# A change to a kernel

A Trainium2 kernel in raw Bass. Each change is traced through the code before it is run; then its result is given, and at the end why.

## The inputs

From the reference program:

~~~python
D_MODEL = 1024
BATCH = 1
SEQ = 512
DEPTH = 1
HEAD_DIM = 64
N_MOBA_HEADS = 6
N_FOX_HEADS = 6
CONV_CH = 256
MOBA_W = N_MOBA_HEADS * HEAD_DIM
FOX_W = N_FOX_HEADS * HEAD_DIM
MIX_W = MOBA_W + FOX_W + CONV_CH
SPLIT_SIZES = [MOBA_W, MOBA_W, MOBA_W, FOX_W, FOX_W, FOX_W, N_FOX_HEADS, CONV_CH, CONV_CH, CONV_CH]
IN_W = int(sum(SPLIT_SIZES))
SPLIT_IDX = [int(v) for v in np.cumsum(SPLIT_SIZES)[:-1]]
MOBA_BLOCK = 256
MOBA_TOPK = 3
MOBA_Q_CHUNK = 32
FOX_Q_BLOCK = 128
CONV_WIDTH = 3
REL_BUCKETS = 32
REL_MAX_DIST = 128
D_FF = -(-8 * D_MODEL // (3 * 256)) * 256
RMS_EPS = 1e-6
kernel_name = "hybrid_moba_fox_shortconv_block"
_drawn_inputs = setup_inputs
def setup_inputs(seed: int = 0) -> dict:
    key = jax.random.key(seed)
    ks = jax.random.split(key, 14)
    f32 = jnp.float32
    nrm = lambda k, shape, s: (jax.random.normal(k, shape, f32) * s).astype(f32)
    return {
        "x": nrm(ks[0], (BATCH, SEQ, D_MODEL), 1.0),
        "w_in": nrm(ks[1], (DEPTH, D_MODEL, IN_W), D_MODEL ** -0.5),
        "b_f": 2.0 + nrm(ks[2], (DEPTH, N_FOX_HEADS), 0.1),
        "conv_w": nrm(ks[3], (DEPTH, CONV_WIDTH, CONV_CH), CONV_WIDTH ** -0.5),
        "w_out": nrm(ks[4], (DEPTH, MIX_W, D_MODEL), MIX_W ** -0.5),
        "rel_bias": nrm(ks[5], (REL_BUCKETS, N_MOBA_HEADS), 0.5),
        "g_pre_mix": 1.0 + nrm(ks[6], (DEPTH, D_MODEL), 0.05),
        "g_post_mix": 1.0 + nrm(ks[7], (DEPTH, D_MODEL), 0.05),
        "g_pre_ffn": 1.0 + nrm(ks[8], (DEPTH, D_MODEL), 0.05),
        "g_post_ffn": 1.0 + nrm(ks[9], (DEPTH, D_MODEL), 0.05),
        "w_gate": nrm(ks[10], (DEPTH, D_MODEL, D_FF), D_MODEL ** -0.5),
        "w_up": nrm(ks[11], (DEPTH, D_MODEL, D_FF), D_MODEL ** -0.5),
        "w_down": nrm(ks[12], (DEPTH, D_FF, D_MODEL), D_FF ** -0.5),
    }
def setup_inputs(seed=0):
    import zlib
    import numpy as np
    out = dict(_drawn_inputs(seed))
    spreads = {}
    factors = {'b_f': 18.787}
    for name, (base, spread) in spreads.items():
        noise = np.random.default_rng([zlib.crc32(name.encode()), seed]).standard_normal(out[name].shape)
        drawn = base * np.exp(spread * noise) if base else spread * noise
        out[name] = __import__('jax').numpy.asarray(drawn.astype(out[name].dtype))
    for name, factor in factors.items():
        out[name] = (out[name] * factor).astype(out[name].dtype)
    return out
~~~

## The kernel

This version passes the check below. Parts that the changes do not touch are left out, as marked.

~~~python
from contextlib import ExitStack
import concourse.bass as bass
from concourse import mybir
ALU = mybir.AluOpType
ACT = mybir.ActivationFunctionType
F32 = mybir.dt.float32
F32R = mybir.dt.float32r
BF16 = mybir.dt.bfloat16
P = 128
SEQ = 512
D = 1024
TT = SEQ // P
KT = D // P
DH = 64
N_MOBA = 6
N_FOX = 6
PAIRS = (N_MOBA + N_FOX) // 2
MOBA_PAIRS = N_MOBA // 2
CONV_CH = 256
D_FF = 2816
FT = D_FF // P
# ... lines 22 to 24 left out
SCALE = DH ** -0.5
MASKED = -1.0e30
BUCKETS = 32
REL = 640
LO_COL = 32
U_WOUT = 24
U_GU = U_WOUT + KT
# ... lines 32 to 39 stand in the diff
HALF = SEQ // 2
HK = KT // 2
# ... lines 42 to 47 left out
PROJ = (0, 1)
SBANK = (2, 3)
TBANK = (4, 5)
OBANK = 6
VTBANK = 7
# ... lines 53 to 59 stand in the diff
F_GROUP = 3
CONV_GROUP = group(PAIRS, 0)
GROUPS = CONV_GROUP + 6
WOUT_SLOT = ("ext0", 0, 1, 2, 3, "ext1", "ext2", "ext3")
def unit_group(u):
    return group(u // 3, u % 3)
def slot_groups(u):
    if u < U_WOUT:
        return unit_group(u - 4) + 1
    slot = WOUT_SLOT[u - U_WOUT]
# ... lines 70 to 88 left out
def hybrid_block(nc, x, w_in_units, w_f, b_f, conv_w, w_out, rel_bias, bucket_onehot, g_pre_mix, g_post_mix,
                 g_pre_ffn, g_post_ffn, w_gate_units, w_up_units, w_down, out):
    rel_rows = nc.dram_tensor("rel_rows", (N_MOBA, REL), F32, kind="Internal")
    cum_rows = nc.dram_tensor("cum_rows", (N_FOX, SEQ), F32, kind="Internal")
    x1_rows = nc.dram_tensor("x1_rows", (SEQ, D), F32, kind="Internal")
    with ExitStack() as ctx:
        def sem(name):
            return ctx.enter_context(nc.semaphore(name))
        base = (nc.sbuf_base + 63) // 64 * 64
        KB = 1024
        def at(name, offset, shape, dt=F32):
            return nc.alloc_sbuf_tensor_at(name, shape, dt, offset=base + offset)
        o = 0
        x_sb = at("x_sb", o, [P, TT, D])
        h2_f = [at(f"h2_f{t}", o + 4 * KB * t, [P, KT, P]) for t in range(TT)]; o += 16 * KB
        hn_hi = at("hn_hi", o, [P, KT, SEQ], F32R)
# ... lines 105 to 118 stand in the diff
        o += 32 * KB
        raw = [at(f"raw{n}", o + 4 * KB * n, [P, KT, P]) for n in range(RAW)]; o += 4 * KB * RAW
        w_hi = [at(f"w_hi{n}", o + 8 * KB * n, [P, KT, P], F32R) for n in range(4)]
        w_lo = [at(f"w_lo{n}", o + 8 * KB * n + 4 * KB, [P, KT, P], F32R) for n in range(4)]; o += 32 * KB
# ... lines 123 to 141 left out
        bias = at("bias", a + 62 * KB, [P, 2, 2, SEQ])
# ... lines 143 to 147 left out
        mix_y = at("mix_y", a + 16 * KB, [P, 2, D])
        g_post_mix_b = at("g_post_mix_b", a + 56 * KB, [P, D])
# ... lines 150 to 168 stand in the diff
        ident = at("ident", o, [P, P]); o += 512
        ident_b = at("ident_b", o, [P, P], BF16); o += 256
# ... lines 171 to 174 left out
        wf_hl = at("wf_hl", o, [P, KT, LO_COL + N_FOX], F32R); o += 1216
        eps = at("eps", o, [P, 1]); o += 32
# ... lines 177 to 184 stand in the diff
        row_sum = at("row_sum", o, [P, STEPS]); o += 192
        row_inv = at("row_inv", o, [P, STEPS]); o += 192
# ... lines 187 to 194 left out
        bank = ctx.enter_context(nc.psum_tensor("bank", [P, 8, SEQ], F32))
# ... lines 196 to 206 left out
        out_done = sem("out_done")
# ... lines 208 to 211 left out
        sq_done = sem("sq_done")
        std_done = sem("std_done")
# ... lines 214 to 218 left out
        hi_done = sem("hi_done")
        lo_done = sem("lo_done")
# ... lines 221 to 251 left out
        mix_normed = sem("mix_normed")
# ... lines 253 to 256 left out
        h2_lo = sem("h2_lo")
        gate_done = sem("gate_done")
# ... lines 259 to 268 stand in the diff
        y_done = sem("y_done")
        x1_out = [sem(f"x1_out{t}") for t in range(TT)]
        x1_back = sem("x1_back")
# ... lines 272 to 278 left out
        form_lo_done = sem("form_lo_done")
        prod = sem("prod")
        s1_done = sem("s1_done")
        post = sem("post")
# ... lines 283 to 290 stand in the diff
            return raw[u][:, :, :].rearrange("p (h k) n -> p h k n", h=2)
        def split_slot(u):
            if U_WOUT <= u < U_GU:
                slot = WOUT_SLOT[u - U_WOUT]
                if isinstance(slot, int):
                    return w_hi[slot], w_lo[slot]
# ... lines 297 to 304 stand in the diff
        def _(sp):
            def load(u, src, free_value=None):
                if free_value is not None:
                    sp.wait_ge(lo_done, free_value)
                sp.dma_start(raw[u % RAW][:, :, :], src).then_inc(raw_in[u % RAW], 16)
            def unit(w, n):
                return w[n].rearrange("p (k n) -> p k n", n=P)
            def rows(w, k):
                return w[P * k:P * (k + 1), :].rearrange("p (k n) -> p k n", n=P)
            for t in range(TT):
                sp.dma_start(x_sb[:, t, :], x[P * t:P * (t + 1), :]).then_inc(x_in[t], 16)
            load(0, unit(w_in_units, 0))
            sp.dma_start(g_mix_c[:, :], g_pre_mix).then_inc(small_in, 16)
            sp.dma_start(bf_c[:, :], b_f).then_inc(small_in, 16)
# ... lines 319 to 321 left out
            sp.dma_start(relb[0:BUCKETS, :], rel_bias).then_inc(tables_in, 16)
            sp.dma_start(onehot[:, :], bucket_onehot).then_inc(tables_in, 16)
            sp.dma_start(wf_raw[:, :, :], w_f).then_inc(wf_in, 16)
            for u in range(3, U_WOUT):
                load(u, unit(w_in_units, u), u - RAW + 1 if u >= RAW else None)
            for n, k in enumerate(WOUT_ORDER):
                load(U_WOUT + n, rows(w_out, k), U_WOUT + n - RAW + 1)
            for j in range(2 * PLAIN + 4):
                load(U_GU + j, unit((w_gate_units, w_up_units)[j % 2], j // 2), U_GU + j - RAW + 1)
            with sp.Fori(1, SP_PAIRS // 2) as i:
                for par in range(2):
                    sp.wait_ge(form_lo_done, i * 8 + 4 * (par - 1))
# ... lines 334 to 356 stand in the diff
            nc.gpsimd.memset(ident[:, :], 1.0).then_inc(consts_done, 1)
            nc.gpsimd.memset(ident_b[:, :], 1.0).then_inc(consts_done, 1)
# ... lines 359 to 373 left out
            def load_bias(p):
# ... lines 375 to 381 left out
                for h in range(2):
                    if p < MOBA_PAIRS:
                        src = bass.AP(rel_rows, (2 * p + h) * REL, [[1, P], [1, SEQ]])
                    else:
                        src = bass.AP(cum_rows, (2 * (p - MOBA_PAIRS) + h) * SEQ, [[0, P], [1, SEQ]])
# ... lines 387 to 405 left out
            def token_sums(c):
                first, second = h2_f[c], h2_f[c + 2]
# ... lines 408 to 418 left out
            def weight_sums(par, read):
# ... lines 420 to 422 left out
                a11 = gate[:, 0:HK, :]
                a21, a22 = up[:, 0:HK, :], up[:, HK:KT, :]
                nc.gpsimd.tensor_tensor(sum_f[:, 0, :, :], a21, a22, ALU.add).then_inc(form_sum, 1)
                nc.gpsimd.tensor_tensor(sum_f[:, 2, :, :], a11, a21, ALU.subtract).then_inc(form_sum, 1)
# ... lines 427 to 433 left out
            pool.wait_ge(form_lo_done, H3B + 1)
            weight_sums(1, raw_count(1))
            with pool.Fori(1, SP_PAIRS // 2) as i:
                for par in range(2):
                    pool.wait_ge(form_lo_done, i * 8 + (4 * par - 4 + H3B + 1))
# ... lines 439 to 447 stand in the diff
                hi, _ = split_slot(u)
                v = u if value is None else value
                act_e.wait_ge(raw_in[u % RAW], 16 * (v // RAW + 1) if value is None else value)
                nc.scalar.copy(hi[:, :, :], raw[u % RAW][:, :, :]).then_inc(hi_done, 1)
            def sum_squares(n, t, src, junk):
                nc.scalar.activation(junk, src, ACT.Square, accum_out=sumsq[:, n, t:t + 1]).then_inc(sq_done, 1)
                act_e.wait_ge(sq_done, norm_no(n, t))
                nc.scalar.activation(std[:, n, t:t + 1], sumsq[:, n, t:t + 1], ACT.Sqrt, bias=eps[:, :],
                                     scale=1.0 / D).then_inc(std_done, 1)
            nc.scalar.preload_act_table(ACT.Sqrt)
# ... lines 458 to 463 left out
            for k in range(KT):
                act_e.wait_ge(xT_done, k + 1)
                nc.scalar.activation(hn_hi[:, k, :], bank[:, XT_BANKS[k], :], ACT.Copy,
                                     scale=g_mix_c[:, k:k + 1]).then_inc(hn_hi_done, 1)
# ... lines 468 to 474 left out
            def evac_hi(G):
# ... lines 476 to 483 left out
                dst = (q_hl, k_hl)[j][p % 2]
                for h in range(2):
                    last = nc.scalar.activation(dst[0:DH, h, :], bank[DH * h:DH * (h + 1), PROJ[G % 2], :], ACT.Copy,
                                                scale=SCALE if j == 0 else 1.0)
# ... lines 488 to 565 left out
            def evac_h2(t):
                for b in range(2):
                    act_e.wait_ge(h2T_done, 2 * t + b + 1)
                    src = bank[:, TBANK[b], :].rearrange("p (k q) -> p k q", q=P)
# ... lines 570 to 572 left out
                    nc.scalar.copy(h2_f[t][:, 4 * b:4 * b + 4, :], src).then_inc(h2_f_done, 1)
            for t in range(TT):
                if t == TT - 1:
                    for n in range(2):
                        act_e.wait_ge(mix_unit_used, 4 + n)
                        split(U_GU + 2 + n)
# ... lines 579 to 582 left out
                sum_squares(SQ2, t, bank[:, b:b + 2, :].rearrange("p a n -> p (a n)"), mix_sq[:, :])
                act_e.wait_ge(x1_done, t + 1)
                sum_squares(SQ3, t, x_sb[:, t, :], mix_sq[:, :])
            evac_h2(TT - 1)
# ... lines 587 to 595 stand in the diff
                act_e.wait_ge(raw_in[2 * par], read)
                nc.scalar.copy(form_hi[par][:, A11:A12 + 1, :, :], halves_of(2 * par)).then_inc(form_hi_done, 1)
            def sum_hi(par, first, count):
                if first == S3:
                    act_e.wait_ge(form_sum, count)
                act_e.wait_ge(form_rest_sum, count - (first == S1))
                nc.scalar.copy(form_hi[par][:, first:first + 2, :, :], sum_f[:, first - S1:first - S1 + 2, :, :]
                               ).then_inc(form_hi_done, 1)
            def up_hi(par, read):
                act_e.wait_ge(raw_in[2 * par + 1], read)
                nc.scalar.copy(form_hi[par][:, A22, :, :], raw[2 * par + 1][:, HK:KT, :]).then_inc(form_hi_done, 1)
            def silu_second(q, par):
                act_e.wait_ge(post, q * 5 + (C12 + 1))
# ... lines 609 to 629 left out
            for n in (T2, T3, T1, T4):
                nc.scalar.copy(tok_hi[:, n, :, :], tok_f[:, n, :, :]).then_inc(tok_hi_done, 1)
            for f in range(PLAIN):
                silu(f, f)
            def turn(q, par):
                more = not isinstance(q, int) or q < LAST_Q
                if more:
                    if isinstance(q, int) and q == 0:
                        act_e.wait_ge(h2_lo, 2 * TT)
                        act_e.wait_ge(up_done, PLAIN)
# ... lines 640 to 656 stand in the diff
            with act_e.Fori(1, SP_PAIRS // 2 - 1) as i:
                for par in range(2):
                    turn(i * 2 + par, par)
# ... lines 660 to 710 stand in the diff
                dve.wait_ge(std_done, norm_no(n, t))
                nc.vector.reciprocal(rstd[:, n, t:t + 1], std[:, n, t:t + 1]).then_inc(rstd_done, 1)
                dve.wait_ge(rstd_done, norm_no(n, t))
            nc.vector.memset(relb[BUCKETS:BUCKETS + 1, :], MASKED).then_inc(after_set, 1)
            for t in range(TT):
                inverse_std(SQ1, t)
                nc.vector.tensor_scalar(xn[:, t, :], x_sb[:, t, :], rstd[:, SQ1, t:t + 1], None,
                                        ALU.mult).then_inc(xn_done, 1)
# ... lines 719 to 732 left out
            def conv_tail(G):
                c, m = divmod(G - CONV_GROUP, 3)
                src = bank[:, PROJ[G % 2], :]
# ... lines 736 to 924 left out
            def form_rest(q, par, part):
# ... lines 926 to 930 left out
                else:
                    first = S1 if part == H3A else S3
                    src, sl = sum_f[:, first - S1:first - S1 + 2, :, :], slice(first, first + 2)
# ... lines 934 to 952 left out
            def product_of(q, par):
                dve.wait_ge(post, q * 5 + (C21 + 1))
                dve.wait_ge(silu_done, q * 2 + (PLAIN + 2))
                dst = act[:, q + PLAIN, :] if isinstance(q, int) else \
                    act[:, bass.ds(q + PLAIN, 1), :].rearrange("p o n -> p (o n)")
                nc.vector.tensor_tensor(dst, up_sb[:, par, :], silu_g[:, par, :], ALU.mult).then_inc(act_done, 1)
            def sum_v6(q, par):
                dve.wait_ge(s1_done, q + 1)
                dve.wait_ge(prod, q * 7 + (P6 + 1))
                nc.vector.tensor_tensor(sp_v6[:, :], bank[:, SBANKS[par][1], 0:HALF], sp_s1[:, :], ALU.add
                                        ).then_inc(post, 1)
            def sum_v67(q, par):
                dve.wait_ge(prod, q * 7 + (P7 + 1))
                dve.wait_ge(post, q * 5 + (V6 + 1))
                nc.vector.tensor_tensor(sp_v67[:, :], bank[:, SBANKS[par][2], 0:HALF], sp_v6[:, :], ALU.add
                                        ).then_inc(post, 1)
            def up_second(q, par):
                dve.wait_ge(prod, q * 7 + (P5 + 1))
                dve.wait_ge(post, q * 5 + (V67 + 1))
                nc.vector.tensor_tensor(up_sb[:, par, HALF:SEQ], bank[:, SBANKS[par][3], 0:HALF], sp_v67[:, :],
                                        ALU.add).then_inc(post, 1)
            def up_first(q, par):
# ... lines 975 to 986 stand in the diff
            for part in (H3A, H3B, H2):
                form_rest(0, 0, part)
            for m, n in enumerate((T2, T3, T1, T4)):
                dve.wait_ge(tok_hi_done, m + 1)
                nc.vector.tensor_tensor(tok_lo[:, n, :, :], tok_f[:, n, :, :], tok_hi[:, n, :, :], ALU.subtract
                                        ).then_inc(tok_lo_done, 1)
            for f in range(PLAIN):
                gated(f)
            def turn(q, par):
                more = not isinstance(q, int) or q < LAST_Q
                before = not isinstance(q, int) or q >= 1
                if before:
                    gate_second(q - 1, 1 - par)
                if more:
# ... lines 1001 to 1021 stand in the diff
                up_first(q, par)
            for q in range(2):
                turn(q, q)
            with dve.Fori(1, SP_PAIRS // 2 - 1) as i:
                for par in range(2):
                    turn(i * 2 + par, par)
            for q in (LAST_Q - 1, LAST_Q):
# ... lines 1029 to 1070 stand in the diff
                (sh, sl), (mh, ml) = st, mv
                nc.tensor.matmul(out_ap, sh, mh, start=first, stop=False)
                nc.tensor.matmul(out_ap, sh, ml, start=False, stop=False)
                return nc.tensor.matmul(out_ap, sl, mh, start=False, stop=last)
            pe.wait_ge(consts_done, 5)
            for t in range(TT):
                pe.wait_ge(xn_done, t + 1)
                for k in range(6):
                    mm = nc.tensor.transpose(bank[:, XT_BANKS[k], P * t:P * (t + 1)],
                                             xn[:, t, P * k:P * (k + 1)], ident[:, :])
                    if t == TT - 1:
                        mm.then_inc(xT_done, 1)
            def proj_step(G, u, k):
# ... lines 1084 to 1087 left out
                hi, lo = w_hi[u % 4], w_lo[u % 4]
                mm = product(bank[:, PROJ[G % 2], :], (hi[:, k, :], lo[:, k, :]), (hn_hi[:, k, :], hn_lo[:, k, :]),
# ... lines 1090 to 1098 left out
            def pass_of(j, ks, weight, part, first=False, last=False):
                for k in ks:
                    mm = nc.tensor.matmul(bank[:, PROJ[j], :], weight[j][:, k, :], part[:, k, :],
# ... lines 1102 to 1105 left out
            for k in early:
# ... lines 1107 to 1111 left out
                if 1 <= k <= 2:
                    for t in range(TT):
                        mm = nc.tensor.transpose(bank[:, XT_BANKS[5 + k], P * t:P * (t + 1)],
# ... lines 1115 to 1279 left out
            def block_product(bank_no, par, form, mv, first):
                for k in range(HK):
                    st = form_hi[par][:, form, k, :], form_lo[par][:, form, k, :]
                    (sh, sl), (mh, ml) = st, mv(k)
                    out_ap = bank[:, bank_no, 0:HALF]
                    nc.tensor.matmul(out_ap, sh, mh, start=first and k == 0, stop=False, skip_group_check=True)
                    nc.tensor.matmul(out_ap, sh, ml, start=False, stop=False, skip_group_check=True)
                    mm = nc.tensor.matmul(out_ap, sl, mh, start=False, stop=k == HK - 1, skip_group_check=True)
# ... lines 1288 to 1292 left out
            def pair(q, par):
# ... lines 1294 to 1314 left out
                block_product(a_bank, par, A12, direct(HK, 0), False)
                pe.wait_ge(form_lo_done, q * 4 + (H2 + 1))
                if first_pair:
                    pe.wait_ge(tok_lo_done, 4)
                pe.wait_ge(post, q * 5 + (V67 + 1))
                block_product(d_bank, par, A22, tokens(T4), False)
                pe.wait_ge(post, q * 5 + (C22 + 1))
                block_product(c_bank, par, S4, direct(HK, HALF), False)
            for q in range(2):
                pair(q, q)
# ... lines 1325 to 1365 stand in the diff
    dist = np.maximum(np.arange(REL) - (P - 1), 0)
    exact = BUCKETS // 2
    far = np.log(np.maximum(dist, 1).astype(np.float32) / np.float32(exact)) / np.float32(math.log(128 / exact))
    large = np.minimum(exact + (far * np.float32(BUCKETS - exact)).astype(np.int32), BUCKETS - 1)
    bucket = np.where(dist < exact, dist, large)
    bucket = np.where(np.arange(REL) < P - 1, BUCKETS, bucket)
    return (np.arange(BUCKETS + 1)[:, None] == bucket[None, :]).astype(np.float32)
def kernel(x, w_in, b_f, conv_w, w_out, rel_bias, g_pre_mix, g_post_mix, g_pre_ffn, g_post_ffn, w_gate, w_up,
           w_down):
# ... lines 1375 to 1377 left out
    def units(w):
# ... lines 1379 to 1407 left out
    for name, a in arrays.items():
        a = np.ascontiguousarray(a)
        ins[f"in_{name}"] = a
        args.append(nc.dram_tensor(f"in_{name}", a.shape, mybir.dt.from_np(a.dtype), kind="ExternalInput").ap())
# ... lines 1412 to 1415 left out
~~~

## The check

Each version is built for the chip and then run in the instruction-level simulator with its race detector on. The run must end, and the outputs must be finite and agree with the reference within bounds. A version can fail by a data race, a semaphore race, a deadlock, NaN or inf, wrong values, a read of memory that it has not written, or a refusal by the build. The simulator fills memory that was never written with NaN and refuses most reads of bytes that still belong to an earlier tile.

## Change 1, to the kernel above

~~~diff
--- before.py
+++ after.py
@@ -32,8 +32,18 @@
 U_DOWN = U_GU + 2 * FT
 WOUT_ORDER = [6, 0, 1, 2, 3, 4, 7, 5]
 RAW = 4
-LOOP_DOWN = 16
-LAST = FT - LOOP_DOWN
+DK = FT // 2
+DOWN_PRODUCTS = 7
+DOWN_GROUPS = ((3, 5), (5, 7), (7, 9), (9, 11), (0, 2), (2, 3))
+DG = len(DOWN_GROUPS)
+DOWN_SPLITS = DOWN_PRODUCTS * DG
+DSLOTS = 4
+A_BANK, B_BANK, C_BANK = 0, 2, 4
+DOWN_CHAIN = ((A_BANK, True), (C_BANK, True), (A_BANK, False), (C_BANK, False), (A_BANK, False), (B_BANK, True),
+              (A_BANK, False))
+DOWN_SOURCE = (("x", "in", 1), ("x", "added", 1), ("x", "added", 2), ("y", "in", 1), ("y", "added", 1), ("y", "in", 2),
+               ("x", "added", 3))
+TAIL_GROUP = 2
 PLAIN = 2
 SP_PAIRS = FT - PLAIN
 LAST_Q = SP_PAIRS - 1
@@ -53,7 +63,6 @@
 XT_BANKS = (2, 3, 4, 5, 6, 7, 2, 3)
 MIX_BANKS = (2, 0, 2, 0)
 GU_BANKS = ((6, 7), (2, 3))
-DOWN_BANKS = (0, 4, 6, 2)
 STEPS = 8 * PAIRS
 def group(p, j):
     return j if p == 0 else 4 + 3 * (p - 1) + j
@@ -105,14 +114,9 @@
         hn_lo = at("hn_lo", o + 16 * KB, [P, KT, SEQ], F32R)
         sp_s1, sp_v6, sp_v67, sp_g2 = (at(name, o + (2 * k + 1) * KB, [P, HALF])
                                        for k, name in enumerate(("sp_s1", "sp_v6", "sp_v67", "sp_g2")))
-        last3 = o
-        lact_hi = at("lact_hi", o + 8 * KB, [P, LAST, SEQ], F32R)
-        lact_lo = at("lact_lo", o + 20 * KB, [P, LAST, SEQ], F32R); o += 32 * KB
+        o += 32 * KB
         cat_hi = at("cat_hi", o, [P, KT, SEQ], F32R)
         cat_lo = at("cat_lo", o + 16 * KB, [P, KT, SEQ], F32R)
-        last_at = [o, o + 8 * KB, o + 16 * KB, last3]
-        last_hi = [at(f"last_hi{n}", last_at[n], [P, KT, P], F32R) for n in range(4)]
-        last_lo = [at(f"last_lo{n}", last_at[n] + 4 * KB, [P, KT, P], F32R) for n in range(4)]
         tok_hi = at("tok_hi", o, [P, 4, HK, HALF], F32R)
         tok_f = at("tok_f", o + 16 * KB, [P, 4, HK, HALF])
         tok_lo = at("tok_lo", o + 16 * KB, [P, 4, HK, HALF], F32R)
@@ -150,19 +154,27 @@
         g_pre_ffn_b = at("g_pre_ffn_b", a + 60 * KB, [P, D])
         mix_sq = at("mix_sq", a + 64 * KB, [P, D])
         act = at("act", a, [P, FT, SEQ])
-        silu_g = at("silu_g", a + 58 * KB, [P, 2, SEQ])
-        for n, where in enumerate((a + 48 * KB, 72 * KB)):
-            last_hi.append(at(f"last_hi{4 + n}", where, [P, KT, P], F32R))
-            last_lo.append(at(f"last_lo{4 + n}", where + 4 * KB, [P, KT, P], F32R))
+        silu_g = at("silu_g", a + 59 * KB, [P, 2, SEQ])
         form_hi = [at("form_hi0", 96 * KB, [P, 7, HK, P], F32R), at("form_hi1", 0, [P, 7, HK, P], F32R)]
         form_lo = [at("form_lo0", a + 44 * KB, [P, 7, HK, P], F32R), at("form_lo1", 112 * KB, [P, 7, HK, P], F32R)]
-        sum_f = at("sum_f", a + 62 * KB, [P, 4, HK, P])
-        act_hi = at("act_hi", a + 62 * KB, [P, 2, SEQ], F32R)
-        act_lo = at("act_lo", a + 66 * KB, [P, 2, SEQ], F32R)
-        g_post_ffn_b = at("g_post_ffn_b", a + 56 * KB, [P, D])
-        ff_y = at("ff_y", a, [P, TT, D])
-        ff_sq = at("ff_sq", a + 16 * KB, [P, D])
-        o = a + 70 * KB
+        sum_f = at("sum_f", a + 63 * KB, [P, 4, HK, P])
+        down_x = at("down_x", 74 * KB, [P, DK, SEQ])
+        down_y = at("down_y", 48 * KB, [P, DK, SEQ])
+        down_s = at("down_s", 0, [P, DK, HALF])
+        da_hi = [at("da_hi0", 96 * KB, [P, DK, HALF], F32R), at("da_hi1", 16 * KB, [P, DK, HALF], F32R)]
+        da_lo = [at("da_lo0", a + 44 * KB, [P, DK, HALF], F32R), at("da_lo1", 27 * KB, [P, DK, HALF], F32R)]
+        dw_hi = [at(f"dw_hi{n}", where, [P, 2, SEQ], F32R)
+                 for n, where in enumerate((107 * KB, a + 67 * KB, 112 * KB, 120 * KB))]
+        dw_lo = [at(f"dw_lo{n}", where, [P, 2, SEQ], F32R)
+                 for n, where in enumerate((a + 63 * KB, a + 55 * KB, 116 * KB, 124 * KB))]
+        c21 = at("c21", 11 * KB, [P, 2, SEQ])
+        c11 = at("c11", 38 * KB, [P, 2, SEQ])
+        c12 = at("c12", 42 * KB, [P, 2, SEQ])
+        c22 = at("c22", 70 * KB, [P, 2, SEQ])
+        x1_sb = at("x1_sb", 48 * KB, [P, TT, D])
+        g_post_ffn_b = at("g_post_ffn_b", a + 59 * KB, [P, D])
+        ff_sq = at("ff_sq", a + 71 * KB, [P, SEQ])
+        o = a + 71 * KB
         up_sb = at("up_sb", o, [P, 2, SEQ])
         probs.append(at("probs2", o, [P, SEQ])); o += 2 * KB
         o_top = at("o_top", o, [DH, SEQ]); o += 2 * KB
@@ -177,8 +189,8 @@
         bf_c = at("bf_c", o, [N_FOX, 1]); o += 32
         relb = at("relb", o, [BUCKETS + 1, N_MOBA]); o += 32
         sumsq = at("sumsq", o, [P, 4, TT]); o += 64
-        half_sum = at("half_sum", o, [P, 2]); o += 32
-        half_eps = at("half_eps", o, [P, 1]); o += 32
+        half_sum = at("half_sum", o, [P, TT, 2]); o += 32
+        half_eps = at("half_eps", o, [P, TT]); o += 32
         std = at("std", o, [P, 4, TT]); o += 64
         rstd = at("rstd", o, [P, 4, TT]); o += 64
         neg_max = at("neg_max", o, [P, STEPS]); o += 192
@@ -259,10 +271,19 @@
         up_done = sem("up_done")
         silu_done = sem("silu_done")
         act_done = sem("act_done")
-        act_hi_done = sem("act_hi_done")
-        act_lo_done = sem("act_lo_done")
-        down_done = sem("down_done")
+        down_in = {"x": [sem(f"down_x_in{g}") for g in range(DG)], "y": [sem(f"down_y_in{g}") for g in range(DG)]}
+        down_added = {"x": [sem(f"down_x_added{g}") for g in range(DG)],
+                      "y": [sem(f"down_y_added{g}") for g in range(DG)]}
+        down_sum = sem("down_sum")
+        da_hi_done = sem("da_hi_done")
+        da_lo_done = sem("da_lo_done")
+        dw_hi_done = sem("dw_hi_done")
+        dw_lo_done = sem("dw_lo_done")
+        dw_used = sem("dw_used")
         down_tile = sem("down_tile")
+        kept = sem("kept")
+        joined = sem("joined")
+        half_sq_done = sem("half_sq_done")
         half_eps_done = sem("half_eps_done")
         half_scaled = sem("half_scaled")
         ff_normed = sem("ff_normed")
@@ -283,8 +304,25 @@
         SQ1, SQ2, SQ3, SQ4 = range(4)
         def norm_no(n, t):
             return {SQ1: t + 1, SQ2: TT + 2 * t + 1, SQ3: TT + 2 * t + 2, SQ4: 3 * TT + t + 1}[n]
-        def nth(u):
-            return u + 1 if u < U_DOWN else u + 1 - 2 * SP_PAIRS
+        def down_block(f_half, n_half, g):
+            k0, k1 = DOWN_GROUPS[g]
+            return w_down[P * (DK * f_half + k0):P * (DK * f_half + k1),
+                          SEQ * n_half:SEQ * (n_half + 1)].rearrange("(k p) n -> p k n", p=P)
+        def down_raw(s):
+            n, g = divmod(s, DG)
+            which, by, count = DOWN_SOURCE[n]
+            k0, k1 = DOWN_GROUPS[g]
+            return ((down_x, down_y)[which == "y"][:, k0:k1, :], (down_in if by == "in" else down_added)[which][g],
+                    16 * count)
+        def down_form(n):
+            first, second = slice(0, HALF), slice(HALF, SEQ)
+            if n == 0:
+                return act[:, 0:DK, first]
+            if n == 5:
+                return act[:, DK:FT, first]
+            if n == 6:
+                return act[:, DK:FT, second]
+            return down_s[:, :, :]
         def raw_count(q):
             return 16 * ((U_GU + 2 * PLAIN + 2 * q) // RAW + 1)
         def halves_of(u):
@@ -297,8 +335,6 @@
                 return ext_hi[int(slot[3])], ext_lo[int(slot[3])]
             if U_GU <= u < U_GU + 2:
                 return fst_hi[u - U_GU], fst_lo[u - U_GU]
-            if u >= U_DOWN + LOOP_DOWN:
-                return last_hi[u - U_DOWN - LOOP_DOWN], last_lo[u - U_DOWN - LOOP_DOWN]
             return w_hi[u % 4], w_lo[u % 4]
         block = ctx.enter_context(nc.Block())
         @block.sync
@@ -334,23 +370,31 @@
                     for n, w in enumerate((w_gate_units, w_up_units)):
                         load(U_GU + 2 * par + n,
                              w[bass.ds(i * 2 + (par + PLAIN), 1)].rearrange("o p (k n) -> (o p) k n", n=P))
-            for j in range(4):
-                sp.wait_ge(form_lo_done, 4 * (SP_PAIRS - 1 + j // 2))
-                load(U_DOWN + j, rows(w_down, j))
-            with sp.Fori(1, LOOP_DOWN // 4) as i:
-                for j in range(4):
-                    load(U_DOWN + j, w_down[bass.ds(i * (4 * P) + P * j, P), :].rearrange("p (k n) -> p k n", n=P),
-                         i * 4 + (nth(U_DOWN) + j - RAW))
-            for f in range(LOOP_DOWN, FT):
-                load(U_DOWN + f, rows(w_down, f), nth(U_DOWN + f) - RAW)
-            for t in range(TT - 1):
-                sp.wait_ge(y_done, t + 1)
-                sp.dma_start(out[P * t:P * (t + 1), :], ff_y[:, t, :]).then_inc(out_done, 16)
-            for h in range(2):
-                sp.wait_ge(y_done, TT + h)
-                sp.dma_start(out[P * (TT - 1):SEQ, SEQ * h:SEQ * (h + 1)], ff_y[:, TT - 1, SEQ * h:SEQ * (h + 1)]
-                             ).then_inc(out_done, 16)
-            sp.wait_ge(out_done, 16 * (TT + 1))
+            def load_down(which, f_half, n_half, g):
+                k0, k1 = DOWN_GROUPS[g]
+                dst = (down_x, down_y)[which == "y"]
+                sp.dma_start(dst[:, k0:k1, :], down_block(f_half, n_half, g)).then_inc(down_in[which][g], 16)
+            for g in range(DG):
+                if g % 2 == 0 and g < 4:
+                    sp.wait_ge(form_lo_done, 4 * (SP_PAIRS - 1 + g // 2))
+                if g == 4:
+                    sp.wait_ge(prod, 7 * SP_PAIRS)
+                load_down("x", 0, 0, g)
+            for g in range(DG):
+                load_down("y", 1, 1, g)
+            for g in range(DG):
+                sp.wait_ge(dw_lo_done, DG * 4 + g + 1)
+                load_down("y", 1, 0, g)
+            def store(n, t, h, src):
+                sp.wait_ge(y_done, n + 1)
+                sp.dma_start(out[P * t:P * (t + 1), SEQ * h:SEQ * (h + 1)], src).then_inc(out_done, 16)
+            for t in range(2):
+                store(2 * t, t, 0, c11[:, t, :])
+                store(2 * t + 1, t, 1, c12[:, t, :])
+            for t in range(2):
+                store(4 + 2 * t, 2 + t, 1, c22[:, t, :])
+                store(5 + 2 * t, 2 + t, 0, c21[:, t, :])
+            sp.wait_ge(out_done, 16 * 2 * TT)
         @block.gpsimd
         def _(pool):
             nc.gpsimd.memset(eps[:, :], EPS).then_inc(consts_done, 1)
@@ -439,9 +483,23 @@
                     weight_sums(par, i * 16 + raw_count(par))
             pool.wait_ge(act_done, FT)
             pool.dma_start(g_post_ffn_b[:, :], g_post_ffn.partition_broadcast(P)).then_inc(g_ffn_in, 16)
-            pool.wait_ge(prod, 7 * SP_PAIRS)
+            def add_down(which, f_half, n_half, n, g):
+                k0, k1 = DOWN_GROUPS[g]
+                dst = (down_x, down_y)[which == "y"]
+                pool.wait_ge(dw_lo_done, DG * n + g + 1)
+                pool.dma_start(dst[:, k0:k1, :], down_block(f_half, n_half, g), accum_op=ALU.add
+                               ).then_inc(down_added[which][g], 16)
+            for g in range(DG):
+                add_down("x", 0, 1, 0, g)
+            for g in range(DG):
+                add_down("x", 1, 1, 1, g)
+            for g in range(DG):
+                add_down("x", 1, 0, 2, g)
+            for g in range(DG):
+                add_down("y", 0, 1, 3, g)
+            pool.wait_ge(dw_lo_done, DG * 6)
             for t in range(TT):
-                pool.dma_start(x_sb[:, t, :], x1_rows.ap()[P * t:P * (t + 1), :]).then_inc(x1_back, 16)
+                pool.dma_start(x1_sb[:, t, :], x1_rows.ap()[P * t:P * (t + 1), :]).then_inc(x1_back, 16)
         @block.scalar
         def _(act_e):
             def split(u, value=None):
@@ -587,9 +645,23 @@
             def silu(f, par):
                 act_e.wait_ge(gate_done, f + 1)
                 nc.scalar.activation(silu_g[:, par, :], bank[:, GU_BANKS[par][0], :], ACT.Silu).then_inc(silu_done, 1)
-            def act_split(f, n):
-                dst = act_hi[:, n, :] if n < 2 else lact_hi[:, n - 2, :]
-                nc.scalar.copy(dst, act[:, f, :]).then_inc(act_hi_done, 1)
+            def down_hi(s):
+                src, sem_in, count = down_raw(s)
+                act_e.wait_ge(sem_in, count)
+                if s >= DSLOTS:
+                    act_e.wait_ge(dw_used, s - DSLOTS + 1)
+                k0, k1 = DOWN_GROUPS[s % DG]
+                nc.scalar.copy(dw_hi[s % DSLOTS][:, 0:k1 - k0, :], src).then_inc(dw_hi_done, 1)
+            def down_form_hi(n):
+                if 1 <= n <= 4:
+                    act_e.wait_ge(down_sum, n)
+                if n >= 2:
+                    act_e.wait_ge(dw_used, DG * (n - 1))
+                nc.scalar.copy(da_hi[n % 2][:, :, :], down_form(n)).then_inc(da_hi_done, 1)
+            def keep(n, dst):
+                b = DOWN_CHAIN[n][0]
+                act_e.wait_ge(dw_used, DG * (n + 1))
+                nc.scalar.copy(dst[:, :, :], bank[:, b:b + 2, :]).then_inc(kept, 1)
             def gate_hi(par, read, used):
                 if used is not None:
                     act_e.wait_ge(prod, used)
@@ -640,17 +712,15 @@
                     forms(q + 1, 1 - par, tail=False)
                 else:
                     act_e.wait_ge(prod, 7 * LAST_Q)
-                    split(U_DOWN)
-                    split(U_DOWN + 1)
                 if not isinstance(q, int) or q >= 1:
                     silu_second(q - 1, 1 - par)
                 keep_p1(q, par)
                 if more:
                     forms(q + 1, 1 - par, head=False)
                 else:
+                    down_form_hi(0)
                     act_e.wait_ge(form_lo_done, 4 * SP_PAIRS)
-                    for f in range(2):
-                        act_split(f, f)
+                    down_hi(0)
                 silu_first(q, par)
             for q in range(2):
                 turn(q, q)
@@ -660,51 +730,44 @@
             for q in (LAST_Q - 1, LAST_Q):
                 turn(q, q % 2)
             silu_second(LAST_Q, LAST_Q % 2)
+            down_hi(1)
             act_e.wait_ge(prod, 7 * SP_PAIRS)
-            split(U_DOWN + 2)
-            split(U_DOWN + 3)
-            act_e.wait_ge(act_done, FT)
-            def down_turn(i, j):
-                act_e.wait_ge(down_done, i * 4 + (j + 1))
-                split(U_DOWN + 4 + j, i * 16 + 16 * ((U_DOWN + 4) // RAW + 1))
-                if isinstance(i, int):
-                    act_split(4 * i + j + 2, j % 2)
-                else:
-                    nc.scalar.copy(act_hi[:, j % 2, :], act[:, bass.ds(i * 4 + (j + 2), 1), :].rearrange(
-                        "p o n -> p (o n)")).then_inc(act_hi_done, 1)
-            with act_e.Fori(0, LOOP_DOWN // 4 - 1) as i:
-                for j in range(4):
-                    down_turn(i, j)
-            for n in range(2):
-                f = LOOP_DOWN - 4 + n
-                act_e.wait_ge(down_done, f + 1)
-                act_split(f + 2, n)
-                split(U_DOWN + LOOP_DOWN + n)
-            for n in range(LAST):
-                act_split(LOOP_DOWN + n, 2 + n)
-                if n + 2 < LAST:
-                    split(U_DOWN + LOOP_DOWN + n + 2)
-            for t in range(TT - 1):
+            keep_at = {DG + 4: (0, c11), 2 * DG + 4: (1, c22), 3 * DG + 4: (2, c12)}
+            for s in range(2, DOWN_SPLITS):
+                down_hi(s)
+                if s % DG == 3 and s // DG + 1 < DOWN_PRODUCTS:
+                    down_form_hi(s // DG + 1)
+                if s in keep_at:
+                    keep(*keep_at[s])
+            def half_square(n, t, h, src):
+                nc.scalar.activation(ff_sq[:, :], src, ACT.Square, accum_out=half_sum[:, t, h:h + 1]
+                                     ).then_inc(half_sq_done, 1)
+                act_e.wait_ge(half_sq_done, n + 1)
+            def first_half(n, t, h, src):
+                half_square(n, t, h, src)
+                nc.scalar.activation(half_eps[:, t:t + 1], half_sum[:, t, h:h + 1], ACT.Identity, bias=eps[:, :],
+                                     scale=1.0 / D).then_inc(half_eps_done, 1)
+            def second_half(n, t, h, src):
+                half_square(n, t, h, src)
+                act_e.wait_ge(half_eps_done, TT)
+                nc.scalar.activation(std[:, SQ4, t:t + 1], half_sum[:, t, h:h + 1], ACT.Sqrt,
+                                     bias=half_eps[:, t:t + 1], scale=1.0 / D).then_inc(std_done, 1)
+            act_e.wait_ge(joined, 2)
+            for t in range(2):
+                first_half(t, t, 1, c12[:, t, :])
+            for t in range(2):
+                first_half(2 + t, 2 + t, 1, c22[:, t, :])
+            act_e.wait_ge(joined, 3)
+            for t in range(2):
+                second_half(4 + t, t, 0, c11[:, t, :])
+            for t in range(2):
                 act_e.wait_ge(down_tile, t + 1)
-                b = DOWN_BANKS[t]
-                sum_squares(SQ4, t, bank[:, b:b + 2, :].rearrange("p a n -> p (a n)"), ff_sq[:, :])
-            t, b = TT - 1, DOWN_BANKS[TT - 1]
-            for h in range(2):
-                act_e.wait_ge(down_tile, TT + h)
-                nc.scalar.activation(ff_sq[:, 0:SEQ], bank[:, b + h, :], ACT.Square,
-                                     accum_out=half_sum[:, h:h + 1]).then_inc(sq_done, 1)
-                act_e.wait_ge(sq_done, norm_no(SQ4, t) + h)
-                if h == 0:
-                    nc.scalar.activation(half_eps[:, :], half_sum[:, 0:1], ACT.Identity, bias=eps[:, :],
-                                         scale=1.0 / D).then_inc(half_eps_done, 1)
-                    act_e.wait_ge(half_eps_done, 1)
-            nc.scalar.activation(std[:, SQ4, t:t + 1], half_sum[:, 1:2], ACT.Sqrt, bias=half_eps[:, :],
-                                 scale=1.0 / D).then_inc(std_done, 1)
+                second_half(6 + t, 2 + t, 0, bank[:, A_BANK + t, :])
         @block.vector
         def _(dve):
             def split(u, value=None):
                 hi, lo = split_slot(u)
-                dve.wait_ge(hi_done, nth(u) if value is None else value)
+                dve.wait_ge(hi_done, u + 1 if value is None else value)
                 nc.vector.tensor_tensor(lo[:, :, :], raw[u % RAW][:, :, :], hi[:, :, :],
                                         ALU.subtract).then_inc(lo_done, 1)
             def inverse_std(n, t):
@@ -975,12 +1038,36 @@
                 dve.wait_ge(prod, q * 7 + (P4 + 1))
                 nc.vector.tensor_tensor(up_sb[:, par, 0:HALF], bank[:, SBANKS[par][2], 0:HALF], sp_v6[:, :],
                                         ALU.add).then_inc(post, 1)
-            def act_split(f, n, count):
-                hi = act_hi[:, n, :] if n < 2 else lact_hi[:, n - 2, :]
-                lo = act_lo[:, n, :] if n < 2 else lact_lo[:, n - 2, :]
-                src = act[:, f, :] if isinstance(f, int) else act[:, bass.ds(f, 1), :].rearrange("p o n -> p (o n)")
-                dve.wait_ge(act_hi_done, count)
-                nc.vector.tensor_tensor(lo, src, hi, ALU.subtract).then_inc(act_lo_done, 1)
+            def down_lo(s):
+                k0, k1 = DOWN_GROUPS[s % DG]
+                src, _, _ = down_raw(s)
+                dve.wait_ge(dw_hi_done, s + 1)
+                nc.vector.tensor_tensor(dw_lo[s % DSLOTS][:, 0:k1 - k0, :], src, dw_hi[s % DSLOTS][:, 0:k1 - k0, :],
+                                        ALU.subtract).then_inc(dw_lo_done, 1)
+            def down_form_lo(n):
+                dve.wait_ge(da_hi_done, n + 1)
+                nc.vector.tensor_tensor(da_lo[n % 2][:, :, :], down_form(n), da_hi[n % 2][:, :, :], ALU.subtract
+                                        ).then_inc(da_lo_done, 1)
+            def down_sums(n):
+                a11, a12 = act[:, 0:DK, 0:HALF], act[:, DK:FT, 0:HALF]
+                a21, a22 = act[:, 0:DK, HALF:SEQ], act[:, DK:FT, HALF:SEQ]
+                if n >= 2:
+                    dve.wait_ge(down_sum, n - 1)
+                    dve.wait_ge(da_lo_done, n)
+                else:
+                    dve.wait_ge(act_done, FT)
+                in0, in1, op = {1: (a21, a22, ALU.subtract), 2: (down_s[:, :, :], a11, ALU.subtract),
+                                3: (down_s[:, :, :], a12, ALU.add), 4: (a11, a21, ALU.subtract)}[n]
+                nc.vector.tensor_tensor(down_s[:, :, :], in0, in1, op).then_inc(down_sum, 1)
+            def join(n, dst, from_bank_first, op, kept_no):
+                b = DOWN_CHAIN[n][0]
+                dve.wait_ge(dw_used, DG * (n + 1))
+                dve.wait_ge(kept, kept_no)
+                for t in range(2):
+                    pair_in = bank[:, b + t, :], dst[:, t, :]
+                    in0, in1 = pair_in if from_bank_first else pair_in[::-1]
+                    last = nc.vector.tensor_tensor(dst[:, t, :], in0, in1, op)
+                last.then_inc(joined, 1)
             second_sum(0, 0)
             form_rest(0, 0, H1)
             fourth_sum(0, 0)
@@ -1001,21 +1088,18 @@
                     second_sum(q + 1, 1 - par)
                     form_rest(q + 1, 1 - par, H1)
                     fourth_sum(q + 1, 1 - par)
-                else:
-                    split(U_DOWN)
-                    split(U_DOWN + 1)
                 if before:
                     product_of(q - 1, 1 - par)
                 sum_v6(q, par)
                 if more:
                     form_rest(q + 1, 1 - par, H3A)
                 else:
-                    act_split(0, 0, 1)
+                    down_form_lo(0)
                 sum_v67(q, par)
                 if more:
                     form_rest(q + 1, 1 - par, H3B)
                 else:
-                    act_split(1, 1, 2)
+                    down_lo(0)
                 up_second(q, par)
                 if more:
                     form_rest(q + 1, 1 - par, H2)
@@ -1029,42 +1113,45 @@
                 turn(q, q % 2)
             gate_second(LAST_Q, LAST_Q % 2)
             product_of(LAST_Q, LAST_Q % 2)
-            split(U_DOWN + 2)
-            split(U_DOWN + 3)
-            with dve.Fori(0, LOOP_DOWN // 4 - 1) as i:
-                for j in range(4):
-                    split(U_DOWN + 4 + j, i * 4 + nth(U_DOWN + 4 + j))
-                    act_split(i * 4 + (j + 2), j % 2, i * 4 + (j + 3))
-            for n in range(2):
-                f = LOOP_DOWN - 2 + n
-                act_split(f, n, f + 1)
-                split(U_DOWN + LOOP_DOWN + n)
-            for n in range(LAST):
-                act_split(LOOP_DOWN + n, 2 + n, LOOP_DOWN + n + 1)
-                if n + 2 < LAST:
-                    split(U_DOWN + LOOP_DOWN + n + 2)
+            down_lo(1)
+            for s in range(2, DOWN_SPLITS):
+                n, g = divmod(s, DG)
+                down_lo(s)
+                if g == 2 and n + 1 <= 4:
+                    down_sums(n + 1)
+                if g == 4:
+                    if n + 1 < DOWN_PRODUCTS:
+                        down_form_lo(n + 1)
+                    if n == 4:
+                        join(3, c12, True, ALU.subtract, 3)
+                    if n == 5:
+                        join(4, c22, False, ALU.subtract, 2)
+            join(5, c11, True, ALU.add, 1)
             dve.wait_ge(g_ffn_in, 16)
-            dve.wait_ge(act_lo_done, FT)
+            g_half = [g_post_ffn_b[:, SEQ * h:SEQ * (h + 1)] for h in range(2)]
+            dve.wait_ge(half_sq_done, 4)
+            for t in range(2):
+                nc.vector.tensor_tensor(c22[:, t, :], c22[:, t, :], g_half[1], ALU.mult).then_inc(half_scaled, 1)
             dve.wait_ge(x1_back, 16 * TT)
-            for t in range(TT - 1):
+            for t in range(2):
                 inverse_std(SQ4, t)
-                b = DOWN_BANKS[t]
-                nc.vector.scalar_tensor_tensor(out=ff_y[:, t, :], in0=bank[:, b:b + 2, :].rearrange("p a n -> p (a n)"),
-                                               scalar=rstd[:, SQ4, t:t + 1], in1=g_post_ffn_b[:, :], op0=ALU.mult,
-                                               op1=ALU.mult).then_inc(ff_normed, 1)
-                dve.wait_ge(ff_normed, t + 1)
-                nc.vector.tensor_tensor(ff_y[:, t, :], ff_y[:, t, :], x_sb[:, t, :], ALU.add).then_inc(y_done, 1)
-            t, b = TT - 1, DOWN_BANKS[TT - 1]
-            halves = (slice(0, SEQ), slice(SEQ, D))
-            for h, c in enumerate(halves):
-                dve.wait_ge(sq_done, norm_no(SQ4, t) + h)
-                nc.vector.tensor_tensor(ff_y[:, t, c], bank[:, b + h, :], g_post_ffn_b[:, c], ALU.mult
+                for h, c in enumerate((c11, c12)):
+                    nc.vector.scalar_tensor_tensor(out=c[:, t, :], in0=c[:, t, :], scalar=rstd[:, SQ4, t:t + 1],
+                                                   in1=g_half[h], op0=ALU.mult, op1=ALU.mult).then_inc(ff_normed, 1)
+                for h, c in enumerate((c11, c12)):
+                    dve.wait_ge(ff_normed, 2 * t + h + 1)
+                    nc.vector.tensor_tensor(c[:, t, :], c[:, t, :], x1_sb[:, t, SEQ * h:SEQ * (h + 1)], ALU.add
+                                            ).then_inc(y_done, 1)
+            for t in range(2):
+                dve.wait_ge(half_sq_done, 7 + t)
+                nc.vector.tensor_tensor(c21[:, t, :], bank[:, A_BANK + t, :], g_half[0], ALU.mult
                                         ).then_inc(half_scaled, 1)
-            inverse_std(SQ4, t)
-            dve.wait_ge(half_scaled, 2)
-            for c in halves:
-                nc.vector.scalar_tensor_tensor(out=ff_y[:, t, c], in0=ff_y[:, t, c], scalar=rstd[:, SQ4, t:t + 1],
-                                               in1=x_sb[:, t, c], op0=ALU.mult, op1=ALU.add).then_inc(y_done, 1)
+                inverse_std(SQ4, 2 + t)
+                dve.wait_ge(half_scaled, 3 + t)
+                for h, c in ((1, c22), (0, c21)):
+                    nc.vector.scalar_tensor_tensor(out=c[:, t, :], in0=c[:, t, :], scalar=rstd[:, SQ4, 2 + t:3 + t],
+                                                   in1=x1_sb[:, 2 + t, SEQ * h:SEQ * (h + 1)], op0=ALU.mult,
+                                                   op1=ALU.add).then_inc(y_done, 1)
         @block.tensor
         def _(pe):
             def product(out_ap, st, mv, first, last):
@@ -1325,41 +1412,46 @@
             with pe.Fori(1, SP_PAIRS // 2) as i:
                 for par in range(2):
                     pair(i * 2 + par, par)
-            def down(units, acts, t, first, last, halves=range(2)):
-                for h in halves:
-                    c = slice(4 * h, 4 * h + 4)
-                    mm = product(bank[:, DOWN_BANKS[t] + h, :],
-                                 (acts[0][:, P * t:P * (t + 1)], acts[1][:, P * t:P * (t + 1)]),
-                                 (units[0][:, c, :].rearrange("p k n -> p (k n)"),
-                                  units[1][:, c, :].rearrange("p k n -> p (k n)")), first, last)
+            def down_mm(n, k, slot, j, t, first, last):
+                b = DOWN_CHAIN[n][0]
+                (sh, sl), (mh, ml) = (da_hi[n % 2], da_lo[n % 2]), (dw_hi[slot], dw_lo[slot])
+                tokens_of = slice(P * t, P * (t + 1))
+                out_ap = bank[:, b + t, :]
+                nc.tensor.matmul(out_ap, sh[:, k, tokens_of], mh[:, j, :], start=first and DOWN_CHAIN[n][1],
+                                 stop=False, skip_group_check=True)
+                nc.tensor.matmul(out_ap, sh[:, k, tokens_of], ml[:, j, :], start=False, stop=False,
+                                 skip_group_check=True)
+                return nc.tensor.matmul(out_ap, sl[:, k, tokens_of], mh[:, j, :], start=False, stop=last,
+                                        skip_group_check=True)
+            def down_group(n, g, ts):
+                s = DG * n + g
+                k0, k1 = DOWN_GROUPS[g]
+                for k in range(k0, k1):
+                    for t in ts:
+                        mm = down_mm(n, k, s % DSLOTS, k - k0, t, g == 0 and k == k0, g == DG - 1 and k == k1 - 1)
                 return mm
-            pe.wait_ge(mix_normed, TT)
-            def down_turn(j, count, first):
-                pe.wait_ge(act_lo_done, count)
-                for t in range(TT):
-                    if first and t == 2:
-                        pe.wait_ge(silu_done, 2 * LAST_Q + PLAIN + 1)
-                        pe.wait_ge(post, 5 * SP_PAIRS)
-                    mm = down((w_hi[j], w_lo[j]), (act_hi[:, j % 2, :], act_lo[:, j % 2, :]), t, first, False)
-                mm.then_inc(down_done, 1)
             pe.wait_ge(silu_done, 2 * LAST_Q + PLAIN - 1)
             pe.wait_ge(post, 5 * LAST_Q)
-            for j in range(4):
-                pe.wait_ge(lo_done, nth(U_DOWN + j))
-                down_turn(j, j + 1, j == 0)
-            with pe.Fori(1, LOOP_DOWN // 4) as i:
-                for j in range(4):
-                    pe.wait_ge(lo_done, i * 4 + nth(U_DOWN + j))
-                    down_turn(j, i * 4 + (j + 1), False)
-            for t in range(TT):
-                for halves in ((range(2),) if t < TT - 1 else ((0,), (1,))):
-                    for n in range(LAST):
-                        if t == 0:
-                            pe.wait_ge(lo_done, nth(U_DOWN + LOOP_DOWN + n))
-                            pe.wait_ge(act_lo_done, LOOP_DOWN + n + 1)
-                        mm = down((last_hi[n], last_lo[n]), (lact_hi[:, n, :], lact_lo[:, n, :]), t, False,
-                                  n == LAST - 1, halves)
-                    mm.then_inc(down_tile, 1)
+            for n in range(DOWN_PRODUCTS):
+                pe.wait_ge(da_lo_done, n + 1)
+                if 2 <= n <= 4:
+                    pe.wait_ge(kept, n - 1)
+                if n == 5:
+                    pe.wait_ge(silu_done, 2 * LAST_Q + PLAIN + 1)
+                    pe.wait_ge(post, 5 * SP_PAIRS)
+                if n == 6:
+                    pe.wait_ge(joined, 2)
+                for g in range(DG):
+                    if n == DOWN_PRODUCTS - 1 and g >= TAIL_GROUP:
+                        break
+                    pe.wait_ge(dw_lo_done, DG * n + g + 1)
+                    down_group(n, g, range(2)).then_inc(dw_used, 1)
+            for t in range(2):
+                for g in range(TAIL_GROUP, DG):
+                    if t == 0:
+                        pe.wait_ge(dw_lo_done, DG * (DOWN_PRODUCTS - 1) + g + 1)
+                    mm = down_group(DOWN_PRODUCTS - 1, g, (t,))
+                mm.then_inc(down_tile, 1)
 def bucket_table():
     import math
     import numpy as np
~~~

### Trace

1. The hunks, in order.
 - Constants: 16+6 streaming is replaced by seven products × six k-groups (42 splits, four weight slots).
 - Layout: `last_*`, `lact_*`, `act_hi/lo` and `ff_y` go; `down_x/y/s`, `da_*`, `dw_*`, `c11..c22` and `x1_sb` come. `silu_g`, `sum_f` and `up_sb` move up 1 KiB.
 - `half_sum` and `half_eps` become per token tile. New semaphores are added, 24 of them per-group DMA ones.
 - SP: group loads, second `y` load, eight stores. Pool: accumulating DMAs, then `x1_sb`.
 - ACT: `down_hi`, `down_form_hi`, `keep`, half norms. DVE: `down_lo`, `down_form_lo`, `down_sums`, `join`, tail. PE: `down_group` on banks 0-1, 4-5, 2-3.

2. Does the algebra give w_down's product? Let T = a21-a22. `down_sums` gives T, T-a11, T-a11+a12, a11-a21. The weights are B11; B11+B12; that +B22; B22; B22+B12; B21; the sum of all four.
 - c12 = (P1+P3)-(P0+P2). The T terms cancel, leaving a11·B12 + a12·B22.
 - c22 = P1-(P0+P2+P4) = -T·B22 + a21(B12+B22) = a21·B12 + a22·B22. `from_bank_first` False reverses the pair to `dst - bank`, the sign wanted.
 - c11 = P0+P5. Bank A after product 6 is a21·B11 + a22·B21.
 All four quadrants come out correctly.

3. Do weight versions match their waits? Group g of `down_x` gets 16 on `down_in`, then `down_added` 16, 32, 48; products 1, 2, 6 wait for exactly these. `down_y` gets `down_in` 16, one add, `down_in` 32 for product 5. Each rewrite waits `dw_lo_done` ≥ 6n+g+1, which follows the DVE read, which follows the ACT copy through `dw_hi_done`. The Trainium skill warns that an accumulate beside another access loses data and wants the earlier DMA's semaphore; that chain includes ACT's wait on that semaphore, so no two writers of one group overlap. Accumulate is issued from GpSimd, where the skill requires it.

4. Slots over time. s=0..3 use slots 0..3; `down_hi(4)` waits `dw_used` ≥ 1; s=22 waits 19; s=41 waits 38. PE increments 36 times for products 0..5 and twice in product 6 before `break`, 38 in all. The tail keeps s=38..41 in slots 2,3,0,1 without reuse. DVE's write to `dw_lo` follows `dw_hi_done`, hence the same `dw_used`.

5. Addresses (KiB). `down_x` 74-96: k=3 begins at 80, so the first four groups fall exactly on raw0..raw3, and the last two on 74-80 of `tok_lo`. Groups 0 and 1 wait `form_lo_done` 76 (pair 18 finished with raw0/1), 2 and 3 wait 80, 4 and 5 and all of `down_y` (48-70, over tok) wait `prod` 140. `down_s` 0-11, c21 11-15, `da_hi1` 16-27, `da_lo1` 27-38, c11 38-42, c12 42-46, c22 70-74 are disjoint.

6. Are early writes safe? `down_form_hi(0)` writes 96-107 over `form_hi0`; ACT has passed `prod` 7*LAST_Q = 133, so pair 18 is done. `da_lo0` is behind `da_hi_done`. `dw_lo0` and `dw_hi1` lie on `sum_f`; ACT's `form_lo_done` 80 precedes both. `dw_lo1` a+55..59 meets the freed tail of `form_lo0` and stops where `silu_g` starts. Slots 2 and 3 cover `form_lo1` and follow ACT's `prod` 140. `da_hi1` covers `sp_*`; it waits `down_sum` 1, behind `act_done` FT.

7. Does `down_form_hi(0)` read unwritten `act`? It reads f 0..10; f=10 is pair 8. No act wait is printed there. By then ACT has passed `post` for pair 18, whose DVE work follows many turns after pair 8. The `silu_g` reuse wait is in left-out lines of silu_first, so only the in-order DVE evidence is visible.

8. Form reuse. `down_form_hi(2)` at s=9 waits `dw_used` 6 and `down_sum` 2; `down_form_hi(6)` at s=33 waits 30. `down_sums(2)` at s=8 waits `da_lo_done` 2, so both readers of the old sum are finished. DVE at s=2 makes sum 1, ACT takes it after s=3, DVE takes the low part after s=4: no cycle.

9. PSUM. Bank A is read by `keep(0)` after `dw_used` 6 while product 1 writes C; product 2 waits `kept` 1. C is read after 12; product 3 waits 2. A again after 18; product 4 waits 3. `join(3)` reads C while 4 writes A; `join(4)` reads A while 5 writes B; product 6 waits `joined` 2. `join(5)` reads B, never rewritten. Product 0 waits `silu_done` 39 and `post` 95; product 5 waits 41 and 100, freeing 2-3. Starts occur once per bank chain at k=3, each covering its whole bank, so the later start=False matmuls add.

10. Could the joins stall? `join(4)` follows `down_lo(34)`; `dw_hi(34)` needs `dw_used` 31, which is product 5's first group and does not need that join. ACT s=40 needs 37, which needs `joined` 2, already possible at s=34. All of it advances.

11. Norm tail. `half_sq_done` reaches 4 after the c12 and c22 squares; only then DVE scales c22. `half_eps_done` reaches 4 before any `second_half`. `std_done` continues at 13..16 per `norm_no`. DVE reads bank 0+t after `half_sq_done` 7+t, behind `down_tile`; ACT may then read the other bank, so there is no collision. `half_scaled` 2 from c22 plus one per t gives 3 and 4, as waited. `ff_sq` covers dead `up_sb`.

12. `x1_sb` 48-64 loads after `dw_lo_done` 36, the last `down_y` read. `y_done` order c11,c12,c11,c12,c22,c21,c22,c21 equals the store order; 8×16 = 128 is the final wait. `g_post_ffn_b` takes `silu_g`'s bytes after `act_done` FT, and no slot overlaps it.

13. Space: the top grows by 1 KiB. The value of `a` and several small buffers are left out, so the total cannot be formed.

14. Weighing. No fault was found on the printed lines. The riskiest new access is the accumulating DMA into `down_x`, closed by `pool.wait_ge(dw_lo_done, DG * n + g + 1)`. What remains is the unseen 1 KiB of space and the unseen act ordering of step 7. A pass is the forecast.

Verdict before the run: it passes the check (chance of passing: 79 in 100).

### Result

The version passed the check. It also gave the right result on a Trainium2 chip.

## Why change 1 passed

A near version failed with a data race:

~~~text
RaceCondition: Single-core race (core 0)
WRITE(c22_140) without proper synchronization with prior op READ(c22_140) which is Activation instruction #436, but this WRITE is only synchronized with Activation instructions through #431.
Prior Instruction I-1443 : ACT Activation out=[dt.float32@ff_sq_143_set:[[512, 128], [1, 512]], dt.float32@half_sum_158_set+5:[[8, 128], [1, 1]]] in=[dt.float32@c22_140_set:[[1024, 128], [1, 512]], 0, 1, 0] func=ActivationFunctionType.Square  update:S[half_sq_done]++1
[cut]
~~~

From that version to this one:

~~~diff
--- before.py
+++ after.py
@@ -1130,5 +1130,5 @@
             dve.wait_ge(g_ffn_in, 16)
             g_half = [g_post_ffn_b[:, SEQ * h:SEQ * (h + 1)] for h in range(2)]
-            dve.wait_ge(joined, 3)
+            dve.wait_ge(half_sq_done, 4)
             for t in range(2):
                 nc.vector.tensor_tensor(c22[:, t, :], c22[:, t, :], g_half[1], ALU.mult).then_inc(half_scaled, 1)
~~~

The easiest place to break is DVE scaling `c22` in place, `nc.vector.tensor_tensor(c22[:, t, :], c22[:, t, :], g_half[1], ALU.mult)`. ACT must first square the unscaled `c22` in `first_half(2 + t, 2 + t, 1, c22[:, t, :])`. The line that keeps this right is `dve.wait_ge(half_sq_done, 4)`: the c12 squares give counts 1 and 2, the c22 squares 3 and 4.

The near version waited `joined` ≥ 3 instead. DVE's own `join` calls increment that semaphore, so it shows that the sums were written and says nothing of ACT's reads. The message names the pair: a WRITE of `c22_140` against the read by Activation #436, with synchronization only through #431. That Activation is a Square that writes `half_sum` element 5, which is token tile 2, half 1, so the `t = 0` block of `c22`; its own update is `half_sq_done`, the semaphore now awaited.

The deciding rule is that engines order accesses to shared memory only through semaphores. The Trainium skill's architecture page states it, and the message applies it to a write after a read. This version also gave the right result on a chip. Whether the near version goes wrong on a chip was not run.

The trace in hindsight. The forecast was right. Step 11 decided the place that the near version broke: "`half_sq_done` reaches 4 after the c12 and c22 squares; only then DVE scales c22". Step 14 ranked the accumulating DMA as riskier; its chain in step 3 also holds. Recounted: 42 splits, 38 `dw_used` increments before the tail, `form_lo_done` 76 and 80, `prod` 140, `std_done` 13 to 16, 128 at the final store wait.

Step 7 rested partly on the left-out lines of `silu_first`, and step 13 on the unprinted value of `a`. The pass settles that the space fits and that the simulator reports no race there; the right chip result adds one run.

To carry over. When a tail scales a buffer in place on one engine after another engine squares it, check that the writer waits on a count that proves the last square complete, such as the reader's own completion semaphore counted past the last square, and not only on a semaphore that the writer's engine increments itself.
